# A change to a kernel

A Trainium2 kernel in raw Bass. Each change is traced through the code before it is run; then its result is given, and at the end why.

## The inputs

From the reference program:

~~~python
D_MODEL = 1024
BATCH = 1
SEQ = 512
DEPTH = 1
NSA_HEADS = 8
NSA_KV_GROUPS = 2
NSA_GROUP = NSA_HEADS // NSA_KV_GROUPS
NSA_HEAD_DIM = 64
ROPE_DIM = NSA_HEAD_DIM // 4
ROPE_THETA = 500000.0
CMP_BLOCK = 32
CMP_STRIDE = 16
CMP_HIDDEN = 256
SLC_BLOCK = 64
SLC_TOPK = 16
WINDOW = 512
Q_BLOCK = 128
RET_HEADS = 4
RET_QK_DIM = 128
RET_V_DIM = 256
RET_CHUNK = 128
RET_ROPE_THETA = 10000.0
D_FF = 2816
CONV_WIDTH = 3
EPS = 1e-6
NEG = -1e30
NSA_Q_W = NSA_HEADS * NSA_HEAD_DIM
NSA_KV_W = NSA_KV_GROUPS * NSA_HEAD_DIM
RET_QK_W = RET_HEADS * RET_QK_DIM
RET_V_W = RET_HEADS * RET_V_DIM
IN_SPLITS = (NSA_Q_W, 6 * NSA_KV_W, 3 * NSA_HEADS, RET_QK_W, RET_QK_W, RET_V_W, RET_V_W, 2 * D_MODEL)
IN_PROJ_W = sum(IN_SPLITS)
DEPTH_2 = 2
CHUNK = 64
PLE_DIM = 256
MIX_WIDTH = D_MODEL // 2
POOL_WINDOWS = (2, 4, 8, 16)
POOL_GROUPS = len(POOL_WINDOWS)
POOL_GROUP_DIM = MIX_WIDTH // POOL_GROUPS
ATTN_HEADS = 4
ATTN_HEAD_DIM = MIX_WIDTH // (2 * ATTN_HEADS)
N_BRANCHES = 3
def setup_inputs(seed=0):
    out = dict(first_inputs(seed))
    for name, value in second_inputs(seed + 1).items():
        if name != "x":
            out[name + "_2"] = value
    return out
def setup_inputs(seed=0):
    import zlib
    import numpy as np
    out = dict(_drawn_inputs(seed))
    spreads = {}
    factors = {'cmp_pe_k': 200.0,
     'cmp_pe_v': 8.0,
     'ret_gn_w': 6.121,
     'norm_ffn_w': 2.694,
     'ffn_conv_b': 4.808,
     'lam_k1_2': 5.075,
     'norm_ple_g_2': 3.775}
    for name, (base, spread) in spreads.items():
        noise = np.random.default_rng([zlib.crc32(name.encode()), seed]).standard_normal(out[name].shape)
        drawn = base * np.exp(spread * noise) if base else spread * noise
        out[name] = jnp.asarray(drawn.astype(out[name].dtype))
    for name, factor in factors.items():
        out[name] = (out[name] * factor).astype(out[name].dtype)
    return out
~~~

## The kernel

This version passes the check below. Parts that the changes do not touch are left out, as marked.

~~~python
from contextlib import ExitStack, contextmanager
import numpy as np
import concourse.bass as bass
from concourse import mybir
F32 = mybir.dt.float32
F32R = mybir.dt.float32r
ALU = mybir.AluOpType
ACT = mybir.ActivationFunctionType
AX = mybir.AxisListType
P = 128
S = 512
QT = S // P
D = 1024
# ... lines 14 to 19 left out
HEADS, KVG, DH = 8, 2, 64
CMP_BLOCK, CMP_STRIDE, CMP_HIDDEN = 32, 16, 256
NCMP = (S - CMP_BLOCK) // CMP_STRIDE + 1
ROPE_DIM, ROPE_THETA = DH // 4, 500000.0
RH, RDK, RDV, RET_THETA = 4, 128, 256, 10000.0
# ... lines 25 to 40 left out
U_YA = U_RET + RH * RET_UNITS
# ... lines 42 to 62 left out
PAR_N = max(C1_N, C2_N)
K_ID, K_ONE, K_BD, K_CAUSAL, K_CHUNK = 0, 128, 256, 384, 512
K_CMPA = 640
K_CMPM = K_CMPA + QT * NCMP
# ... lines 67 to 73 stand in the diff
    def __init__(self, start=0):
        self.base, self.k = start, 0
    def now(self):
        return self.base + self.k
    def due(self, n=1):
        self.k += n
        return self.now()
    def up(self, n=1):
        self.k += n
        return n
@contextmanager
def repeat(eng, n, rises):
    start = [(t.base, t.k) for t, _ in rises]
    with eng.Fori(0, n) as i:
        for (t, rise), (base, k) in zip(rises, start):
            t.base, t.k = base + i * rise + k, 0
        yield i
        for m, (t, rise) in enumerate(rises):
            assert t.k == rise, (f"count {m} of the loop", t.k, rise)
    for (t, rise), (base, k) in zip(rises, start):
        t.base, t.k = base, k + n * rise
def build(nc, stream, xT, tab, decay, rope, par1, par2, pT, out):
    ctx = ExitStack()
    with ctx:
        def sb(name, shape, dt=F32):
            return ctx.enter_context(nc.sbuf_tensor(name, shape, dt))
        def sem(name):
            return ctx.enter_context(nc.semaphore(name))
        bank = [ctx.enter_context(nc.psum_tensor(f"bank{i}", [P, S], F32)) for i in range(2)]
        both = ctx.enter_context(nc.psum_tensor("both", [P, 2 * S], F32))
        bank += [both[:, 0:S], both[:, S:2 * S]]
        bank += [ctx.enter_context(nc.psum_tensor(f"bank{i}", [P, S], F32)) for i in range(4, 8)]
        scores = both[:, :].rearrange("p (e s) -> p e s", e=2)
        b_s0, b_s1, b_cmp, b_o, b_r0, b_r1 = bank[2:8]
# ... lines 108 to 112 left out
        y_hi = sb("y_hi", [P, 12, S], F32R)
        y_lo = sb("y_lo", [P, 12, S], F32R)
# ... lines 115 to 125 left out
        pt = sb("pt", [P, 2, S])
# ... lines 127 to 131 left out
        ones2 = cst[:, K_BD:K_BD + P]
        tile_a, tile_b, tile_d = ta[:, 16:], tb[:, 16:], td[:, 16:]
        eps = small[:, 60:61]
        decay_t = h[:, 0:4, :]
# ... lines 136 to 143 stand in the diff
        at = 6 * S + 1280
        kc = w1(at, 32)
        vc = w1(at + 32, P)
        gn = w1(at + 160, QT * 24).rearrange("p (i c) -> p i c", c=24)
        gates = small[:, 28:52].rearrange("p (i c) -> p i c", c=6)
        hid = w1(at + 256, 128).rearrange("p (k c) -> p k c", c=64)
        hidden_rows = (tile_c, tile_b)
# ... lines 151 to 157 stand in the diff
                 .rearrange("p (m g c) -> p m g c", g=2, c=NCMP) for i in range(2)]
        xc = rp[:, 0:992].rearrange("p (m g c) -> p m g c", g=2, c=NCMP)
        qn = w1(0, 4 * S).rearrange("p (h s) -> p h s", s=S)
        kn = w1(4 * S, 4 * S).rearrange("p (h s) -> p h s", s=S)
# ... lines 162 to 191 left out
        to_transpose = sem("to_transpose")
# ... lines 193 to 200 left out
        scores_ready = sem("scores_ready")
        max_ready = sem("max_ready")
        exp_ready = sem("exp_ready")
        probs_ready = sem("probs_ready")
        probs_transposed = sem("probs_transposed")
# ... lines 206 to 211 stand in the diff
        vector_step = sem("vector_step")
        out_stored = sem("out_stored")
        table_loaded = sem("table_loaded")
        wait_placed = sem("wait_placed")
        block = ctx.enter_context(nc.Block())
        def conv_unit_slot(j):
            return (j // 2) % 2, slice((j % 2) * UNIT, (j % 2 + 1) * UNIT)
# ... lines 219 to 239 left out
        def _(pool):
            def lo_part(u, j):
                s, cols = conv_unit_slot(j)
                pool.wait_ge(hi_done, u + 1)
                for q in range(LO_PARTS):
                    part = slice(cols.start + q * UNIT // LO_PARTS, cols.start + (q + 1) * UNIT // LO_PARTS)
                    pool.tensor_tensor(w_lo[:, s, part], raw[:, s, part], w_hi[:, s, part],
                                       ALU.subtract).then_inc(lo_done, 1)
# ... lines 248 to 252 left out
            with pool.Fori(0, RH) as t:
# ... lines 254 to 268 left out
                hi, lo = (y[:, bass.ds(t * 2, 2), :] for y in (y_hi, y_lo))
                pool.tensor_copy(hi, rg).then_inc(output_rounded, 1)
                pool.wait_ge(output_rounded, t + 1)
                pool.tensor_tensor(lo, rg, hi, ALU.subtract).then_inc(y_tile_ready, 2)
# ... lines 273 to 295 left out
        def _(act):
            def hi_part(u0, j):
                g4 = u0 + (j // 4) * 4
                j %= 4
                s, cols = conv_unit_slot(j)
# ... lines 301 to 303 left out
                act.activation(w_hi[:, s, cols], raw[:, s, cols], ACT.Copy).then_inc(hi_done, 1)
# ... lines 305 to 308 left out
            sump, root = Count(), Count()
            mx, ex = Count(), Count()
            gelu = Count()
            ptp, ptr, pv = Count(), Count(), Count()
# ... lines 313 to 316 left out
            def tile_root(dst, src, scale, load=True):
# ... lines 318 to 320 left out
                act.activation(dst, src, ACT.Sqrt, bias=eps, scale=scale)\
                    .then_inc(root_ready, root.up())
# ... lines 323 to 352 left out
            for j in range(CMP_UNITS):
                if j in (4, 7):
                    load_table(ACT.Gelu_apprx_tanh)
                    kv = j // 6
                    act.wait_ge(evac, U_CMP + kv * 4 + 8)
# ... lines 358 to 368 left out
            def copy_transposed(parts):
                act.wait_ge(values_added, pv.due())
                act.wait_ge(probs_transposed, ptp.due())
                for dst, src in parts:
                    ins = act.activation(dst, src, ACT.Copy)
                ins.then_inc(probs_copied, ptr.up())
# ... lines 375 to 399 left out
            for j in range(YB_UNITS):
                ahead(U_YB, j)
                if j % 2 == 0:
                    act.wait_ge(evac, U_YB + j + 5)
                    act.activation(tile_a, tile_a, ACT.Sigmoid).then_inc(activated, res.up())
# ... lines 405 to 420 left out
            with repeat(act, LAYERS, [(pre, 1), (res, 33), (mx, 16), (ex, 16), (ptp, 16), (ptr, 16),
# ... lines 422 to 472 left out
                with repeat(act, 3, [(res, 8)]) as br:
                    for half in range(2):
                        for j in range(6):
                            ub = ul + L_MERGE + br * 12
                            ahead(ub, half * 6 + j)
                            if j < 4:
                                act.wait_ge(evac, ub + (half * 6 + j + 5))
# ... lines 480 to 494 left out
        def _(pe):
            pe.sem_inc(unit_done, 4)
            pe.sem_inc(values_added, 1)
            a_rdy, y_rdy = Count(), Count()
            sums, sump = Count(), Count()
            tin, tout = Count(), Count()
            cx, cp = Count(), Count()
            score, prb, ptp, ptr, pv = (Count() for _ in range(5))
            ofree = Count()
            rin, rps, rfree = Count(), Count(), Count()
            def product(dst, w, rhs_hi, rhs_lo, nk, first=None, start=True, stop=True):
                s, c0 = w
                for k in range(nk):
                    if first is not None:
                        first(k)
                    cols = slice(c0 + k * P, c0 + (k + 1) * P)
# ... lines 511 to 515 left out
            def unit(u0, j, lag, dsts, rhs, nk, first=None, start=True, stop=True):
                s, cols = conv_unit_slot(j)
                pe.wait_ge(lo_done, u0 * LO_PARTS + (j + 1) * LO_PARTS)
                pe.wait_ge(evac, u0 + (j + 5 - lag))
                hi, lo = rhs
# ... lines 521 to 532 left out
            def square_sum(dst=None, w=None, src=None):
                pe.wait_ge(squares_ready, sums.due())
# ... lines 535 to 537 left out
            def transposes(dst, src, n=QT):
                pe.wait_ge(to_transpose, tin.due())
# ... lines 540 to 552 left out
            def x_tile(k):
                if k > 0:
                    pe.wait_ge(x_square_ready, k)
                    pe.matmul(b_r1[:, :], ones, m[:, k - 1, :], start=k == 1, stop=False,
                              skip_group_check=True)
                next_a(k)
            for j in range(NSA_UNITS):
                unit(0, j, 4, [bank4(j)], a_op(), 8 if j < 11 else 1, x_tile if j == 0 else None)
                if j == 0:
                    pe.wait_ge(x_square_ready, KD)
                    pe.matmul(b_r1[:, :], ones, m[:, KD - 1, :], start=False, stop=True,
                              skip_group_check=True).then_inc(square_sum_done, sump.up())
# ... lines 565 to 570 left out
            def hidden_unit(kv, q):
                j = kv * 4 + q
                s, cols = conv_unit_slot(j)
                pe.wait_ge(lo_done, (U_CMP + j + 1) * LO_PARTS)
                if q == 0:
                    pe.wait_ge(evac, U_CMP + 3 + kv)
                dst = bank[kv][0:KVG * NCMP, 0:CMP_HIDDEN]
                for k in range(4):
                    w = slice(cols.start + k * CMP_HIDDEN, cols.start + (k + 1) * CMP_HIDDEN)
                    x_hi, x_lo = (x[kv][:, 4 * q + k].rearrange("p g c -> p (g c)") for x in (xc_hi, xc_lo))
# ... lines 581 to 584 left out
            def hidden_transposes(kv):
                pe.wait_ge(gelu_ready, cx.due())
                for k in range(2):
                    ins = pe.transpose(b_cmp[:, k * 64:k * 64 + KVG * NCMP],
                                       hidden_rows[kv][0:KVG * NCMP, k * P:(k + 1) * P],
                                       ident[0:KVG * NCMP, 0:KVG * NCMP])
                ins.then_inc(transposed, tout.up())
            def compress(kv):
                pe.wait_ge(hidden_ready, kv + 1)
                w2 = par[:, C1_W2 + kv * 128:C1_W2 + (kv + 1) * 128].rearrange("p (k d) -> p k d", d=DH)
                for g in range(KVG):
                    for k in range(2):
                        hc = hid[:, k, g * NCMP:(g + 1) * NCMP]
                        if kv == 0:
                            ins = pe.matmul(b_r0[g * DH:(g + 1) * DH, 0:NCMP], w2[:, k, :], hc,
                                            start=k == 0, stop=k == 1)
                        else:
                            ins = pe.matmul(b_r1[0:NCMP, g * DH:(g + 1) * DH], hc, w2[:, k, :],
# ... lines 603 to 608 left out
            for q in range(4):
                hidden_unit(1, q)
                if q == 1:
                    hidden_transposes(0)
# ... lines 613 to 619 stand in the diff
                pe.wait_ge(to_transpose, tin.due())
                def ret_scores(a, dst):
                    pe.matmul(dst[:, 0:S - a * P], rk[:, a * P:(a + 1) * P], rq[:, a * P:S],
                                     start=True, stop=True).then_inc(product_ready, rps.up())
                def ret_transposes(dst, src):
                    pe.wait_ge(retention_input_ready, rin.due())
                    for a in range(QT):
                        ins = pe.transpose(dst[:, a * P:(a + 1) * P], src[:, a * P:(a + 1) * P], ident)
                    ins.then_inc(product_ready, rps.up())
                def ret_values(e, dst):
                    at = 0
                    for a in range(QT):
                        n = S - a * P
                        ins = pe.matmul(dst[:, a * P:S], rv[:, a, e * P:(e + 1) * P], rp[:, at:at + n],
                                        start=a == 0, stop=a == QT - 1, skip_group_check=True)
                        at += n
                    ins.then_inc(product_ready, rps.up())
                def attention_scores(j):
# ... lines 638 to 648 stand in the diff
                        pe.transpose(b_s0[:, a * P:(a + 1) * P], prob[:, 0, a * P:(a + 1) * P], ident)
                        pe.transpose(b_s1[:, a * P:(a + 1) * P], prob[:, 1, a * P:(a + 1) * P], ident)
                    pe.transpose(b_cmp[0:NCMP, 0:P], pc[:, 0:NCMP], ident)\
# ... lines 652 to 668 stand in the diff
                        pe.wait_ge(retention_input_ready, rin.due())
                        ret_scores(0, b_r0)
                        ret_scores(1, b_r1)
                    if j == 3:
                        pe.wait_ge(product_read, rfree.due())
                        ret_transposes(b_r0, tile_c)
                        pe.wait_ge(product_read, rfree.due())
                        ret_scores(2, b_r1)
                    if j == 4:
                        pe.wait_ge(product_read, rfree.due())
                        ret_scores(3, b_r0)
                        pe.wait_ge(product_read, rfree.due())
                        ret_transposes(b_r1, tile_b)
                    if j == 5:
                        pe.wait_ge(product_read, rfree.due(2))
                        ret_values(0, b_r0)
                        ret_values(1, b_r1)
                    if j == 6:
                        pe.wait_ge(product_read, rfree.due(2))
                        pe.wait_ge(retention_input_ready, rin.due())
                        pe.matmul(b_r0[:, :], ones, tile_c, start=True, stop=True)\
                            .then_inc(product_ready, rps.up())
# ... lines 691 to 696 left out
                for j in range(RET_UNITS):
# ... lines 698 to 700 left out
                    pe.wait_ge(probs_copied, ptr.due())
# ... lines 702 to 707 left out
                    unit(u0, j, 2, [bank4(2 * j), bank4(2 * j + 1)], rhs, nk, first if j == 0 else None)
            def singles(u0, n, rhs, nk=8, first=None, lags=(), normed=False):
                for j in range(n):
                    unit(u0, j, lags[j] if j < len(lags) else 4, [bank4(j)], rhs, nk,
# ... lines 712 to 718 stand in the diff
                    pe.wait_ge(y_tile_ready, y_rdy.due(RH * 2))
                unit(U_YB, j, first_lags[j] if j < 3 else 4, [bank4(j)],
                     a_op() if j % 2 == 0 else y_op(), 8)
            merged = [8, 9, 10, 11, 4, 5, 6, 7]
            singles(U_MIX, MIX_UNITS, ((lambda k: y_hi[:, merged[k], :]), (lambda k: y_lo[:, merged[k], :])),
# ... lines 724 to 726 left out
            for c in FFN_CHUNKS:
                with repeat(pe, c // 2 - done // 4, []) as b:
# ... lines 729 to 733 left out
            with repeat(pe, LAYERS, [(a_rdy, 24), (y_rdy, 54), (sums, 15), (sump, 15), (tin, 4),
                                     (tout, 4), (rin, 4), (rps, 4), (score, 16), (prb, 16),
                                     (ptp, 16), (ptr, 16), (pv, 16), (ofree, 4)]) as layer:
                ul = layer * L_UNITS + U_L
                def value_transposes(j):
                    result_transposes(ul, j, (b_cmp, b_o)[j % 2], kn[:, j, :])
# ... lines 740 to 743 left out
                def attention_scores(s):
                    hd, i = s // QT, s % QT
                    n = (i + 1) * P
                    if i == 0:
                        pe.wait_ge(retention_input_ready, rin.due())
                    for e, dst in enumerate((b_s0, b_s1)):
                        rows = slice(64 * e, 64 * (e + 1))
                        ins = pe.matmul(dst[:, 0:n], qn[rows, hd, i * P:(i + 1) * P],
                                        kn[rows, hd, 0:n], start=True, stop=True)
                    ins.then_inc(scores_ready, score.up())
                def attention_values(s):
                    hd, i = s // QT, s % QT
                    pe.wait_ge(probs_ready, prb.due())
                    for a in range(i + 1):
                        ins = pe.transpose(b_cmp[:, a * P:(a + 1) * P], prob[:, 0, a * P:(a + 1) * P], ident)
                    ins.then_inc(probs_transposed, ptp.up())
                    if s < 15:
                        attention_scores(s + 1)
                    pe.wait_ge(probs_copied, ptr.due())
                    if i == 0:
                        pe.wait_ge(attention_out_read, ofree.due())
                    for a in range(i + 1):
                        ins = pe.matmul(b_o[:, i * P:(i + 1) * P], vn[:, hd, a, :],
                                        pt[:, 0, a * P:(a + 1) * P], start=a == 0, stop=a == i,
                                        skip_group_check=True)
                    ins.then_inc(values_added, pv.up())
# ... lines 770 to 784 left out
                def mixed(slot, k):
# ... lines 786 to 791 left out
                    if 2 <= slot <= 5:
                        pe.wait_ge(to_transpose, tin.due())
                        g = slot - 2
                        pe.matmul(b_r1[:, :], par[:, C2_POOLW + g * P:C2_POOLW + (g + 1) * P],
                                  (tile_b, tile_d)[POOLED[g]], start=True, stop=True)\
                            .then_inc(product_ready, rps.up())
# ... lines 798 to 804 left out
                with repeat(pe, 3, [(y_rdy, 1)]) as br:
                    ub = ul + L_MERGE + br * 12
                    for half in range(2):
                        for j in range(4):
                            unit(ub, half * 6 + j, [2, 3, 3, 4][j], [bank4(j)], a_op(), 8)
                        if half == 0:
                            pe.wait_ge(y_tile_ready, y_rdy.due())
                        for j in range(2):
                            unit(ub, half * 6 + 4 + j, 3 - j, [bank4(2 * j), bank4(2 * j + 1)],
                                 ((lambda k: y_hi[:, bass.ds(br * 4 + k, 1), :].rearrange("p a s -> p (a s)")),
                                  (lambda k: y_lo[:, bass.ds(br * 4 + k, 1), :].rearrange("p a s -> p (a s)"))), 4)
# ... lines 816 to 820 left out
                with repeat(pe, 3, [(y_rdy, 8)]) as c:
# ... lines 822 to 830 left out
        def _(dve):
            V = dve
            V.sem_inc(evac, 4)
            V.sem_inc(attention_out_read, 1)
            steps = Count()
            a_rdy, y_rdy = Count(), Count()
            pre, res, root = Count(), Count(), Count()
            sums = Count()
            tin, tout = Count(), Count()
# ... lines 840 to 846 stand in the diff
            def leave(u0, j, ins):
                ins.then_inc(evac, 1)
                V.wait_ge(evac, u0 + (j + 5))
            def arrive(u0, j):
# ... lines 851 to 855 left out
            def split(at, src):
                V.tensor_copy(y_hi[:, at, :], src).then_inc(vector_step, steps.up())
                V.wait_ge(vector_step, steps.now())
                V.tensor_tensor(y_lo[:, at, :], src, y_hi[:, at, :], ALU.subtract)\
                    .then_inc(y_tile_ready, y_rdy.up())
                V.wait_ge(y_tile_ready, y_rdy.now())
            def norm_tile(k, g_col, last):
                operand_tile(k, g_col)
                square_tile(k, last)
            def operand_tile(k, g_col):
# ... lines 866 to 869 left out
                V.scalar_tensor_tensor(out=a_lo[:, k, :], in0=h[:, k, :], scalar=g,
                                                in1=a_hi[:, k, :], op0=ALU.mult, op1=ALU.subtract)\
                                                    .then_inc(a_tile_ready, a_rdy.up())
                V.wait_ge(a_tile_ready, a_rdy.now())
            def square_tile(k, last, tmp=tile_a):
# ... lines 875 to 877 left out
                if k:
                    ins = V.tensor_tensor(ssum[:, :], ssum[:, :], tmp, ALU.add)
                    if last:
                        ins.then_inc(squares_ready, sums.up())
                        V.wait_ge(squares_ready, sums.now())
# ... lines 883 to 885 left out
            def rms():
                V.wait_ge(root_ready, root.due())
                V.reciprocal(rstd[:, :], rstd[:, :]).then_inc(vector_step, steps.up())
                V.wait_ge(vector_step, steps.now())
            def rope_in(src, u0, j, swap):
                scaled(tile_a, src, u0, j)
                V.sem_inc(wait_placed, 1)
                V.stream_shuffle(tile_b, tile_a, swap).then_inc(vector_step, steps.up())
            def rope_out(dst, cos, sin):
                V.wait_ge(vector_step, steps.now())
                V.tensor_tensor(tile_b, tile_b, sin, ALU.mult).then_inc(vector_step, steps.up())
                V.tensor_tensor(tile_a, tile_a, cos, ALU.mult).then_inc(vector_step, steps.up())
                V.wait_ge(vector_step, steps.now())
                return V.tensor_tensor(dst, tile_a, tile_b, ALU.add)
            V.memset(small[:, :], 0.0).then_inc(vector_step, steps.up())
# ... lines 901 to 906 stand in the diff
            V.wait_ge(first_gain_landed, 16)
            for k in range(KD):
                V.wait_ge(x_tile_landed[k], 16)
                operand_tile(k, C1_MIX)
# ... lines 911 to 915 left out
            for kv in range(2):
                scaled(tile_a, bank4(kv), 0, kv)
                t16 = tile_a.rearrange("p (c r) -> p c r", r=CMP_STRIDE)
                for g in range(KVG):
                    for par_ in range(2):
                        for half in range(2):
                            src = t16[g * DH:(g + 1) * DH, half:half + NCMP, par_::2]
                            V.tensor_copy(xc[par_ * DH:(par_ + 1) * DH, 8 * half:8 * half + 8, g, :],
# ... lines 924 to 926 left out
                pe_ = par[:, C1_PE + 16 * kv:C1_PE + 16 * kv + 16]
                xf = xc.rearrange("p m g c -> p m (g c)")
                V.tensor_tensor(xf, xf, pe_.unsqueeze(2).to_broadcast([P, 16, 2 * NCMP]), ALU.add)\
                    .then_inc(vector_step, steps.up())
                V.wait_ge(vector_step, steps.now())
                V.tensor_copy(xc_hi[kv], xc).then_inc(vector_step, steps.up())
                V.wait_ge(vector_step, steps.now())
                V.tensor_tensor(xc_lo[kv], xc, xc_hi[kv], ALU.subtract)\
                    .then_inc(y_tile_ready, y_rdy.up())
# ... lines 936 to 949 stand in the diff
                    values(3)
            scaled(prob[:, 0, :], bank4(10), 0, 10)
            arrive(0, 11)
            leave(0, 11, V.tensor_copy(small[:, 21:22], bank4(11)[:, 0:1]))
            V.wait_ge(transposed, tout.due())
            V.tensor_copy(gn, b_r0[:, :].rearrange("p (i c) -> p i c", c=P)[:, :, 0:24])\
                .then_inc(to_activate, pre.up())
            V.wait_ge(to_activate, pre.now())
            def hidden_in(kv):
                arrive(U_CMP, kv * 4 + 3)
                V.tensor_copy(hidden_rows[kv][0:KVG * NCMP, 0:CMP_HIDDEN],
                              bank[kv][0:KVG * NCMP, 0:CMP_HIDDEN]).then_inc(evac, 4)
                V.wait_ge(evac, U_CMP + kv * 4 + 8)
            def hidden_out(kv):
                V.wait_ge(transposed, tout.due())
                V.tensor_copy(hid[:, :, 0:KVG * NCMP],
                              b_cmp[:, 0:128].rearrange("p (k c) -> p k c", c=64)[:, :, 0:KVG * NCMP])\
                    .then_inc(hidden_ready, 1)
                V.wait_ge(hidden_ready, kv + 1)
# ... lines 969 to 972 left out
            V.tensor_copy(kc[:, 0:NCMP], b_r0[:, 0:NCMP]).then_inc(vector_step, steps.up())
            hidden_out(1)
            V.wait_ge(compressed, cp.due())
            V.tensor_copy(vc[0:NCMP, :], b_r1[0:NCMP, 0:P]).then_inc(vector_step, steps.up())
            V.wait_ge(activated, res.due())
            def maxima(i, mask, scale, cmp=0):
                n = (i + 1) * P
                V.wait_ge(scores_ready, score.due())
                diag = scores[:, :, i * P:n]
                V.tensor_tensor(diag, diag, mask.unsqueeze(1).to_broadcast([P, 2, P]), ALU.add)\
                    .then_inc(vector_step, steps.up())
                if cmp:
                    V.tensor_tensor(b_cmp[:, 0:NCMP], b_cmp[:, 0:NCMP],
                                    cst[:, K_CMPA + i * NCMP:K_CMPA + (i + 1) * NCMP], ALU.add)\
# ... lines 987 to 990 left out
                if cmp:
                    V.tensor_reduce(small[:, 8:9], b_cmp[:, 0:NCMP], AX.X, ALU.max)\
# ... lines 993 to 995 left out
                V.tensor_scalar(small[:, 0:b], small[:, 8:8 + b], -scale, None, ALU.mult)\
                    .then_inc(max_ready, mx.up())
                V.wait_ge(max_ready, mx.now())
            causal = cst[:, K_CAUSAL:K_CAUSAL + P]
# ... lines 1000 to 1006 stand in the diff
                    V.tensor_copy(gates[:, :, 3 * g:3 * g + 3], gn[:, :, bass.ds(t * 3 + 12 * g, 3)])\
                        .then_inc(vector_step, steps.up())
                V.wait_ge(vector_step, steps.now())
            def step_maxima(j):
                maxima(j % QT, causal, DH ** -0.5, cmp=1)
            def step_probs(t, j):
# ... lines 1013 to 1018 left out
                V.scalar_tensor_tensor(out=pc[:, 0:NCMP], in0=pc[:, 0:NCMP], scalar=small[:, 12:13],
                                       in1=cst[:, K_CMPM + i * NCMP:K_CMPM + (i + 1) * NCMP],
# ... lines 1021 to 1024 left out
                V.tensor_scalar(pc[:, 0:NCMP], pc[:, 0:NCMP], gate[0], None, ALU.mult)\
                    .then_inc(vector_step, steps.up())
                V.tensor_scalar(prob[:, 1, 0:n], prob[:, 1, 0:n], small[:, 14:15], gate[2],
                                ALU.mult, ALU.mult).then_inc(probs_ready, prb.up())
                V.wait_ge(probs_ready, prb.now())
            def unit_in(t, j):
# ... lines 1031 to 1034 left out
                elif j in (2, 3):
                    dst = tile_c if j == 2 else tile_b
                    scaled(dst, src, u0, j)
                    V.tensor_copy(small[:, 20:21], dst[:, 0:1])\
                        .then_inc(retention_input_ready, rin.up())
                    V.wait_ge(retention_input_ready, rin.now())
                elif j in (4, 7):
                    scaled(row_tile(m, t * 2 + (j - 4) // 3), src, u0, j)
# ... lines 1043 to 1045 left out
            def decayed(t, a, src):
                n = S - a * P
                V.wait_ge(product_ready, rps.due())
                V.tensor_tensor(rp[:, p_at[a]:p_at[a + 1]], src[:, 0:n], row_tile(decay_t, t)[:, 0:n],
                                ALU.mult).then_inc(product_read, rfree.up())
                V.wait_ge(product_read, rfree.now())
            def value_rows(e, src):
                V.wait_ge(product_ready, rps.due())
# ... lines 1054 to 1067 stand in the diff
                    V.reciprocal(tile_c[:, 0:S // 2], tile_c[:, 0:S // 2])\
                        .then_inc(vector_step, steps.up())
                    return
                V.wait_ge(vector_step, steps.now())
# ... lines 1072 to 1075 left out
            def outputs_in():
                V.wait_ge(product_ready, rps.due(2))
                V.tensor_copy(rq, b_r0[:, :]).then_inc(product_read, rfree.up())
                V.wait_ge(product_read, rfree.now())
                V.tensor_copy(rk, b_r1[:, :]).then_inc(product_read, rfree.up())
                V.wait_ge(product_read, rfree.now())
                V.tensor_tensor(tile_c, rq, rk, ALU.add).then_inc(retention_input_ready, rin.up())
                V.wait_ge(retention_input_ready, rin.now())
            def slot(t, j, last=None):
                step_maxima(j)
                if j == 7 and last is None:
                    next_query(t + 1)
                if j == 3:
                    V.wait_ge(y_tile_ready, y_rdy.now())
                if j > 0 and j != 6:
                    unit_in(t, j - 1)
                elif j == 0 and last is not None:
# ... lines 1093 to 1099 stand in the diff
                    rope_out(rq, rope_cr, rope_sr).then_inc(vector_step, steps.up())
                if j == 2:
                    rope_out(rk, rope_cr, rope_sr).then_inc(retention_input_ready, rin.up())
                    V.wait_ge(retention_input_ready, rin.now())
                if last is not None and j < 2:
                    inverse_root(last, j)
                if j == 3:
                    decayed(t, 0, b_r0)
                    decayed(t, 1, b_r1)
                if j == 4:
                    value_rows(0, b_r0)
                    decayed(t, 2, b_r1)
                if j == 5:
                    decayed(t, 3, b_r0)
# ... lines 1114 to 1117 left out
                if j == 7:
                    V.wait_ge(product_ready, rps.due())
                    if last is not None:
# ... lines 1121 to 1123 left out
                    for o in (rq, rk):
                        V.scalar_tensor_tensor(out=o, in0=b_r0[:, :], scalar=-1.0 / RDV, in1=o,
                                               op0=ALU.mult, op1=ALU.add)\
                            .then_inc(vector_step, steps.up())
                    V.wait_ge(vector_step, steps.now())
                    V.tensor_tensor(tile_a, rq, rq, ALU.mult).then_inc(vector_step, steps.up())
                    V.tensor_tensor(ssum[:, :], rk, rk, ALU.mult).then_inc(vector_step, steps.up())
                    V.wait_ge(vector_step, steps.now())
                    V.tensor_tensor(ssum[:, :], ssum[:, :], tile_a, ALU.add)\
                        .then_inc(squares_ready, sums.up())
                    V.wait_ge(squares_ready, sums.now())
                    if last is None:
                        next_gates(t + 1)
            next_query(0)
            next_gates(0)
# ... lines 1139 to 1145 stand in the diff
                for j in range(3):
                    slot(t + 1, j, t)
# ... lines 1148 to 1154 stand in the diff
            V.wait_ge(output_gated, 2 * RH)
            V.tensor_copy(small[:, 20:21], rq[:, 0:1]).then_inc(tables_used, 1)
            V.wait_ge(to_activate, pre.now())
            V.wait_ge(activated, res.due(2))
# ... lines 1159 to 1167 left out
            for n in range(KD):
                scaled(tile_a, bank4(2 * n), U_YB, 2 * n)
                V.wait_ge(activated, res.due())
                arrive(U_YB, 2 * n + 1)
                leave(U_YB, 2 * n + 1, V.tensor_tensor(tile_b, bank4(2 * n + 1), tile_a, ALU.mult))
                V.tensor_tensor(m[:, n, :], m[:, n, :], tile_b, ALU.add)\
# ... lines 1174 to 1182 left out
            def residual(u0, j, n, g_col=None):
                arrive(u0, j)
                leave(u0, j, V.tensor_tensor(h[:, n, :], bank4(j), h[:, n, :], ALU.add))
# ... lines 1186 to 1194 left out
            for c in FFN_CHUNKS:
                with repeat(V, c // 2, [(steps, 14), (pre, 2), (res, 2), (y_rdy, 2)]) as b:
                    for j in range(2):
# ... lines 1198 to 1223 left out
                        hi = y_hi[:, bass.ds(yt, 1), :].rearrange("p a s -> p (a s)")
                        V.tensor_copy(hi, tile_d).then_inc(vector_step, steps.up())
# ... lines 1226 to 1249 left out
            with repeat(V, LAYERS, [(steps, N_LAYER), (a_rdy, 24), (y_rdy, 54), (pre, 1), (res, 33),
# ... lines 1251 to 1277 left out
                V.tensor_scalar(small[:, 18:19], small[:, 17:18], small[:, 16:17], linit,
                                     ALU.subtract, ALU.subtract).then_inc(vector_step, steps.up())
# ... lines 1280 to 1292 left out
                def qk_in(j):
                    x, sq = value[j % 2], square[j % 2]
                    scaled(x, bank4(j), ul + L_QK, j)
                    V.tensor_tensor(sq, x, x, ALU.mult).then_inc(squares_ready, sums.up())
                    V.wait_ge(squares_ready, sums.now())
                def qk_out(j):
                    x, root_tile = value[j % 2], square[j % 2]
                    V.wait_ge(root_ready, root.due())
# ... lines 1301 to 1306 left out
                    if j % 2:
                        ins.then_inc(retention_input_ready, rin.up())
                        V.wait_ge(retention_input_ready, rin.now())
                    else:
                        ins.then_inc(vector_step, steps.up())
                def head_inverse(c, parts=2):
                    if c == 0:
                        V.wait_ge(root_ready, root.due())
                    cols = slice(c * S // parts, (c + 1) * S // parts)
                    V.reciprocal(ssum[:, cols], ssum[:, cols]).then_inc(vector_step, steps.up())
# ... lines 1317 to 1325 left out
                def step_probs(s):
# ... lines 1327 to 1333 left out
                    V.scalar_tensor_tensor(out=prob[:, 0, 0:n], in0=prob[:, 0, 0:n],
                                                  scalar=small[:, 12:13], in1=prob[:, 1, 0:n],
                                                  op0=ALU.mult, op1=ALU.add)\
                                                      .then_inc(probs_ready, prb.up())
                    V.wait_ge(probs_ready, prb.now())
                def pooled_out(g):
                    V.wait_ge(product_ready, rps.due())
# ... lines 1341 to 1351 left out
                def mix(j):
                    if j < 4:
# ... lines 1354 to 1369 left out
                        V.tensor_tensor(y[:, 16:32], y[:, 16:32], ta[:, 16:32], ALU.subtract)\
                            .then_inc(to_transpose, tin.up())
                        V.wait_ge(to_transpose, tin.now())
# ... lines 1373 to 1397 left out
                def attention_out():
                    V.wait_ge(values_added, pv.due(4))
                    V.tensor_copy(tile_c, b_o[:, :]).then_inc(attention_out_read, ofree.up())
                    V.wait_ge(attention_out_read, ofree.now())
                    V.wait_ge(attention_out_read, ofree.now())
                    V.tensor_tensor(ssum[:, :], tile_c, tile_c, ALU.mult)\
                        .then_inc(squares_ready, sums.up())
                    V.wait_ge(squares_ready, sums.now())
# ... lines 1406 to 1511 left out
def _tables():
# ... lines 1513 to 1518 left out
    half = ROPE_DIM // 2
# ... lines 1520 to 1533 left out
    for hd in range(RH):
        gamma = 1.0 - 2.0 ** (-5.0 - hd)
        decay[:, hd] = np.where(dist >= 0, gamma ** np.maximum(dist, 0), 0.0) * RDK ** -0.5
    cst = np.zeros((P, K_N), f)
    cst[:, K_ID:K_ID + P] = np.eye(P)
# ... lines 1539 to 1541 left out
    q, k = np.arange(P)[:, None], np.arange(P)[None, :]
    cst[:, K_CAUSAL:K_CAUSAL + P] = np.where(k <= q, 0.0, NEG)
    cst[:, K_CHUNK:K_CHUNK + P] = np.where(k // 64 <= q // 64, 0.0, NEG)
    for i in range(QT):
        seen = CMP_STRIDE * np.arange(NCMP)[None, :] + CMP_BLOCK - 1 <= i * P + q
        cst[:, K_CMPA + i * NCMP:K_CMPA + (i + 1) * NCMP] = np.where(seen, 0.0, NEG)
        cst[:, K_CMPM + i * NCMP:K_CMPM + (i + 1) * NCMP] = seen
    for g, w in enumerate(POOL_WINDOWS):
        cst[:, K_CNT + 16 * g:K_CNT + 16 * (g + 1)] = 1.0 / np.minimum(np.arange(16) + 1, w)
    return cst, decay.astype(f), rope
def _unit(w, tiles):
    out = np.zeros((P, 8, P), np.float32)
    for at, (k, n) in enumerate(tiles):
        part = w[k * P:(k + 1) * P, n * P:(n + 1) * P]
        out[:, at, :part.shape[1]] = part
    return out.reshape(P, UNIT)
def _full(w, n, k0=0, nk=8):
    return _unit(w, [(k0 + k, n) for k in range(nk)])
def _cols(w, tiles):
    return np.asarray(w).reshape(tiles, P).T
def _stream(x):
    units = []
    w = x["w_in"][0]
    at = np.cumsum([0, 512, 768, 24, 512, 512, 1024, 1024, 2048])
    q_nsa, kv, g_nsa, q_ret, k_ret, v_ret, g_ret, g_m = (w[:, a:b] for a, b in zip(at[:-1], at[1:]))
    heads = q_nsa.reshape(D, HEADS, DH)
    q_nsa = np.concatenate([heads[:, [t, HEADS // 2 + t]].reshape(D, P) for t in range(4)], axis=1)
# ... lines 1569 to 1575 stand in the diff
    for hd in range(RH):
        units += [_full(q_ret, hd), _full(k_ret, hd), _full(v_ret, 2 * hd), _full(v_ret, 2 * hd + 1)]
        units += [_full(g_m, 2 * hd), _full(g_ret, 2 * hd), _full(g_ret, 2 * hd + 1), _full(g_m, 2 * hd + 1)]
    def two(w, j, nk):
        return _unit(w, [(k, 2 * j + o) for o in range(2) for k in range(nk)])
    rows = x["w_nsa_branch"][0].reshape(HEADS, DH, D)
    w_nsa = np.concatenate([rows[[t, HEADS // 2 + t]].reshape(P, D) for t in range(4)])
    units += [two(w_nsa, j, 4) for j in range(4)]
    for n in range(KD):
        units += [_full(g_m, 8 + n), _full(x["w_ret_branch"][0], n)]
    units += [_full(x["w_mix_out"][0], n) for n in range(KD)]
    up, down, t0 = x["w_ffn_up"][0], x["w_ffn_down"][0], 0
    for c in FFN_CHUNKS:
        for b in range(c):
            units += [_full(up, t0 + b), _full(up, FT + t0 + b)]
        units += [_full(down, n, t0, c) for n in range(KD)]
        t0 += c
    for i in range(LAYERS):
# ... lines 1594 to 1596 left out
        units += [_full(v, n) for n in range(4)]
        for n in range(4):
            units += [_full(q, n), _full(k, n)]
        units += [_full(a, n) for n in range(4)]
        for n in range(4):
            units += [_full(cx, n), _full(cc, n)]
        units += [_full(cb, n) for n in range(4)]
        for br, wo in enumerate(("w_pool_out_2", "w_conv_out_2", "w_attn_out_2")):
            for half in range(2):
                units += [_full(gates, br * 8 + half * 4 + n) for n in range(4)]
                units += [two(x[wo][i], half * 2 + j, 4) for j in range(2)]
# ... lines 1608 to 1626 left out
    for kv, (pe, w2) in enumerate((("cmp_pe_k", "cmp_w2_k"), ("cmp_pe_v", "cmp_w2_v"))):
# ... lines 1628 to 1666 left out
~~~

## The check

Each version is built for the chip and then run in the instruction-level simulator with its race detector on. The run must end, and the outputs must be finite and agree with the reference within bounds. A version can fail by a data race, a semaphore race, a deadlock, NaN or inf, wrong values, a read of memory that it has not written, or a refusal by the build. The simulator fills memory that was never written with NaN and refuses most reads of bytes that still belong to an earlier tile.

## Change 1, to the kernel above

~~~diff
--- before.py
+++ after.py
@@ -67,7 +67,7 @@
 K_CNT = K_CMPM + QT * NCMP
 K_N = K_CNT + PH * 16
 SWAP_NSA = [i + 8 if i < 8 else i - 8 if i < 16 else i for i in range(32)]
-N_RET, N_LAYER = 80, 308
+N_RET, N_LAYER = 85, 308
 POOLED = [1, 0, 1, 0]
 SWAP_RET = [(i + 16) % 32 for i in range(32)]
 class Count:
@@ -136,8 +136,8 @@
         rope_cn, rope_sn, rope_cr, rope_sr = (h[:, 4 + i, :] for i in range(4))
         def w1(at, n):
             return work[:, at:at + n]
-        ks, kw = w1(0, S), w1(S, S)
-        vs, vw = (w1((2 + i) * S, S).rearrange("p (a f) -> p a f", f=P) for i in range(2))
+        k_sw = [w1(g * S, S) for g in range(KVG)]
+        v_sw = [w1((2 + g) * S, S).rearrange("p (a f) -> p a f", f=P) for g in range(KVG)]
         rv = w1(4 * S, 2 * S).rearrange("p (a f) -> p a f", f=RDV)
         rp = w1(6 * S, 1280)
         rg = rp[:, 0:2 * S].rearrange("p (e s) -> p e s", e=2)
@@ -151,7 +151,7 @@
         pc = w1(at + 384, 32)
         ptc = w1(at + 416, P)
         rq, rk = h[:, 4, :], h[:, 5, :]
-        qt = tile_d
+        qt, q_turned = tile_d, m[:, 7, :]
         xc_hi = [y_hi[:, 2 * i:2 * i + 2, :].rearrange("p a s -> p (a s)")[:, 0:992]
                  .rearrange("p (m g c) -> p m g c", g=2, c=NCMP) for i in range(2)]
         xc_lo = [y_lo[:, 2 * i:2 * i + 2, :].rearrange("p a s -> p (a s)")[:, 0:992]
@@ -206,6 +206,7 @@
         probs_copied = sem("probs_copied")
         values_added = sem("values_added")
         attention_out_read = sem("attention_out_read")
+        attention_out_rounded = sem("attention_out_rounded")
         retention_input_ready = sem("retention_input_ready")
         product_ready = sem("product_ready")
         product_read = sem("product_read")
@@ -613,7 +614,7 @@
             compress(0)
             hidden_transposes(1)
             compress(1)
-            with repeat(pe, RH, [(score, 8), (prb, 8), (ptp, 8), (ptr, 8), (pv, 8), (ofree, 1),
+            with repeat(pe, RH, [(score, 8), (prb, 8), (ptp, 8), (ptr, 8), (pv, 8), (ofree, 2),
                                  (rin, 4), (rps, 9), (rfree, 8), (sums, 1), (sump, 1),
                                  (tin, 1)]) as t:
                 u0 = t * RET_UNITS + U_RET
@@ -638,11 +639,13 @@
                     g, i = j // QT, j % QT
                     n = (i + 1) * P
                     rows = slice(g * DH, (g + 1) * DH)
-                    q = qt[rows, i * P:(i + 1) * P]
-                    pe.matmul(b_cmp[:, 0:NCMP], q, kc[rows, 0:NCMP], start=True, stop=True)
-                    pe.matmul(b_s0[:, 0:n], q, ks[rows, 0:n], start=True, stop=True)
-                    pe.matmul(b_s1[:, 0:n], q, kw[rows, 0:n], start=True, stop=True)\
-                        .then_inc(scores_ready, score.up())
+                    cols = slice(i * P, (i + 1) * P)
+                    pe.matmul(b_cmp[:, 0:NCMP], qt[rows, cols], kc[rows, 0:NCMP], start=True, stop=True)
+                    for half, dst in enumerate((b_s0, b_s1)):
+                        at = slice(half * DH, (half + 1) * DH)
+                        ins = pe.matmul(dst[:, 0:n], (q_turned if half != g else qt)[at, cols],
+                                        k_sw[g][at, 0:n], start=True, stop=True)
+                    ins.then_inc(scores_ready, score.up())
                 def attention_transposes(j):
                     pe.wait_ge(probs_ready, prb.due())
                     for a in range(j % QT + 1):
@@ -652,17 +655,16 @@
                         .then_inc(probs_transposed, ptp.up())
                 def attention_values(j):
                     g, i = j // QT, j % QT
-                    rows = slice(g * DH, (g + 1) * DH)
-                    if j == 0:
+                    if i == 0:
                         pe.wait_ge(attention_out_read, ofree.due())
                     col = slice(i * P, (i + 1) * P)
-                    pe.matmul(b_o[rows, col], vc[0:NCMP, rows], ptc[0:NCMP, :], start=True, stop=False,
+                    pe.matmul(b_o[0:DH, col], vc[:, g * DH:(g + 1) * DH], ptc, start=True, stop=False,
                               skip_group_check=True)
                     for a in range(i + 1):
-                        pe.matmul(b_o[rows, col], vs[:, a, rows], pt[:, 0, a * P:(a + 1) * P],
-                                  start=False, stop=False, skip_group_check=True)
-                        ins = pe.matmul(b_o[rows, col], vw[:, a, rows], pt[:, 1, a * P:(a + 1) * P],
-                                        start=False, stop=a == i, skip_group_check=True)
+                        for half in range(2):
+                            rows = slice(half * DH, (half + 1) * DH)
+                            ins = pe.matmul(b_o[rows, col], v_sw[g][:, a, rows], pt[:, half, a * P:(a + 1) * P],
+                                            start=half == 1 and a == 0, stop=a == i, skip_group_check=True)
                     ins.then_inc(values_added, pv.up())
                 def retention_products(j):
                     if j == 2:
@@ -712,7 +714,7 @@
                          first if j == 0 else None)
                     if j == 0 and normed:
                         square_sum()
-            pe.wait_ge(attention_out_read, ofree.now() + 1)
+            pe.wait_ge(attention_out_rounded, KVG * RH)
             pairs(U_YA, YA_UNITS, y_op(8), 4)
             for j in range(YB_UNITS):
                 if j == 1:
@@ -840,7 +842,7 @@
             cp = Count()
             score, mx, ex, prb, pv = (Count() for _ in range(5))
             pv.k = 1
-            ofree = Count(1)
+            ofree, rounded = Count(1), Count()
             rin, rps, rfree = Count(), Count(), Count()
             def bank4(j):
                 return bank[(j + 2) % 4][:, :]
@@ -901,6 +903,8 @@
             V.memset(ta[:, 0:16], 0.0).then_inc(vector_step, steps.up())
             V.memset(tb[:, 0:16], 0.0).then_inc(vector_step, steps.up())
             V.memset(td[:, 0:16], 0.0).then_inc(vector_step, steps.up())
+            V.memset(vc, 0.0).then_inc(vector_step, steps.up())
+            V.memset(ptc, 0.0).then_inc(vector_step, steps.up())
             V.wait_ge(vector_step, steps.now())
             V.memset(eps, EPS).then_inc(to_activate, pre.up())
             V.wait_ge(to_activate, pre.now())
@@ -936,14 +940,14 @@
                 V.wait_ge(y_tile_ready, y_rdy.now())
             def values(j):
                 V.wait_ge(transposed, tout.due())
-                V.tensor_copy((vs, vw)[j - 2], (b_r0, b_cmp)[j - 2][:, :].rearrange("p (a f) -> p a f", f=P))\
+                V.tensor_copy(v_sw[j - 2], (b_r0, b_cmp)[j - 2][:, :].rearrange("p (a f) -> p a f", f=P))\
                     .then_inc(vector_step, steps.up())
             for j in (2, 3):
                 scaled(prob[:, j - 2, :], bank4(j), 0, j)
             values(2)
             V.wait_ge(tables_landed, 32)
             for j in range(4, 10):
-                dst = (ks, kw)[j - 4] if j < 6 else m[:, 3 + j - 6, :]
+                dst = k_sw[j - 4] if j < 6 else m[:, 3 + j - 6, :]
                 rope_in(bank4(j), 0, j, SWAP_NSA)
                 rope_out(dst, rope_cn, rope_sn).then_inc(vector_step, steps.up())
                 if j == 4:
@@ -1000,7 +1004,12 @@
             def row_tile(x, n):
                 return x[:, bass.ds(n, 1), :].rearrange("p a s -> p (a s)")
             def next_query(t):
-                V.tensor_copy(qt, row_tile(m, t + 3)).then_inc(to_transpose, tin.up())
+                q = row_tile(m, t + 3)
+                for g in range(KVG):
+                    V.tensor_copy(q_turned[g * DH:(g + 1) * DH, :], q[(1 - g) * DH:(2 - g) * DH, :])\
+                        .then_inc(vector_step, steps.up())
+                V.tensor_copy(qt, q).then_inc(to_transpose, tin.up())
+                V.wait_ge(vector_step, steps.now())
                 V.wait_ge(to_transpose, tin.now())
             def next_gates(t):
                 for g in range(KVG):
@@ -1054,14 +1063,21 @@
                 V.tensor_copy(rv[:, :, e * P:(e + 1) * P], src[:, :].rearrange("p (a f) -> p a f", f=P))\
                     .then_inc(product_read, rfree.up())
                 V.wait_ge(product_read, rfree.now())
-            def attention_out(t):
-                V.wait_ge(values_added, pv.due(8))
-                hi = row_tile(y_hi, t + 8)
-                V.tensor_copy(hi, b_o[:, :]).then_inc(vector_step, steps.up())
-                V.wait_ge(vector_step, steps.now())
-                V.tensor_tensor(row_tile(y_lo, t + 8), b_o[:, :], hi, ALU.subtract)\
+            def attention_out(t, g):
+                rows = slice(g * DH, (g + 1) * DH)
+                low, out_rows = tile_a[0:DH, :], tile_a[rows, :]
+                V.wait_ge(values_added, pv.due(4))
+                V.tensor_copy(low, b_o[DH:P, :]).then_inc(vector_step, steps.up())
+                V.wait_ge(vector_step, steps.now())
+                V.tensor_tensor(out_rows, b_o[0:DH, :], low, ALU.add)\
                     .then_inc(attention_out_read, ofree.up())
                 V.wait_ge(attention_out_read, ofree.now())
+                hi = row_tile(y_hi, t + 8)[rows, :]
+                V.tensor_copy(hi, out_rows).then_inc(vector_step, steps.up())
+                V.wait_ge(vector_step, steps.now())
+                V.tensor_tensor(row_tile(y_lo, t + 8)[rows, :], out_rows, hi, ALU.subtract)\
+                    .then_inc(attention_out_rounded, rounded.up())
+                V.wait_ge(attention_out_rounded, rounded.now())
             def inverse_root(t, half):
                 if half == 0:
                     V.wait_ge(root_ready, root.due())
@@ -1093,7 +1109,9 @@
                     unit_in(last, 7)
                 step_probs(t, j)
                 if last is not None and j == 0:
-                    attention_out(last)
+                    attention_out(last, 1)
+                if j == 4:
+                    attention_out(t, 0)
                 if last is not None and j == 1:
                     V.wait_ge(output_gated, last * 2 + 2)
                 if j == 1:
@@ -1139,7 +1157,7 @@
             for j in range(3):
                 slot(0, j)
             with repeat(V, RH - 1, [(steps, N_RET), (score, 8), (mx, 8), (ex, 8), (prb, 8), (pv, 8),
-                                    (ofree, 1), (rin, 4), (rps, 9), (rfree, 8), (sums, 1), (root, 1),
+                                    (ofree, 2), (rounded, 2), (rin, 4), (rps, 9), (rfree, 8), (sums, 1), (root, 1),
                                     (res, 1), (y_rdy, 2), (tin, 1)]) as t:
                 for j in range(3, 8):
                     slot(t, j)
@@ -1148,7 +1166,7 @@
             for j in range(3, 8):
                 slot(RH - 1, j, RH - 2)
             unit_in(RH - 1, 7)
-            attention_out(RH - 1)
+            attention_out(RH - 1, 1)
             V.tensor_copy(small[:, 21:22], m[:, 7, 0:1]).then_inc(to_activate, pre.up())
             for half in range(2):
                 inverse_root(RH - 1, half)
@@ -1569,7 +1587,9 @@
     perm = np.concatenate([np.r_[16 * j:16 * j + 16, 64 + 16 * j:80 + 16 * j] for j in range(4)])
     perm = np.concatenate([hd * RDK + perm for hd in range(RH)])
     q_ret, k_ret = q_ret[:, perm], k_ret[:, perm]
-    units += [_full(kv, n) for n in (0, 1, 3, 5, 2, 4)]
+    groups = [np.concatenate([kv[:, s * P + g * DH:s * P + (g + 1) * DH] for s in pair], axis=1)
+              for pair in ((3, 5), (2, 4)) for g in range(KVG)]
+    units += [_full(kv, n) for n in (0, 1)] + [_full(w, 0) for w in groups]
     units += [_full(q_nsa, n) for n in range(4)] + [_full(g_nsa, 0), np.zeros((P, UNIT), np.float32)]
     for w1 in (x["cmp_w1_k"][0], x["cmp_w1_v"][0]):
         units += [_unit(w1, [(4 * q + k, n) for k in range(4) for n in range(2)]) for q in range(4)]
~~~

### Trace

1. The hunks, in order.
 - `N_RET` goes from 80 to 85.
 - `ks, kw, vs, vw` become `k_sw[g]`, `v_sw[g]` at the same offsets of `work`.
 - `q_turned = m[:, 7, :]` is new, and so is the semaphore `attention_out_rounded`.
 - The PE loop's `ofree` rises by 2. Scores use half-row tiles, and values write `b_o[0:DH]` and `b_o[DH:P]` with full-K `vc` and `ptc`.
 - The PE wait before `pairs(U_YA...)` is now on `attention_out_rounded` at 8.
 - DVE gains a `rounded` count and memsets of `vc` and `ptc`. `values` and the rope destinations are renamed.
 - `next_query` makes two more copies. `attention_out(t, g)` works per group through `tile_a`, at slot 4 and slot 0.
 - The DVE repeat list and the tail call change. The stream regroups kv columns.

2. Stream. The old order was column blocks 0, 1, 3, 5, 2, 4. The new list is 0, 1, then for pair (3,5) g=0,1, then for pair (2,4) g=0,1. Units 2 and 3 each hold [block 3 group g | block 5 group g], which are V columns. Units 4 and 5 hold [block 2 | block 4], which are K columns. Each array is 1024 x 128, so `_full(w, 0)` takes it whole. `values(j)` puts units 2 and 3 in `v_sw[0]`, `v_sw[1]`; units 4 and 5 go to `k_sw[j - 4]`. Rope acts on each 64-row half, and the old units also held two 64-wide heads. Contents match the names.

3. Scores operands. Is the right query multiplied? For g=0, half=0 uses `qt[0:64]`, and half=1 uses `q_turned[64:128]`, copied from `q[0:64]` when g=1 in `next_query`. For g=1, half=0 uses `q_turned[0:64]` = `q[64:128]`, and half=1 uses `qt[64:128]`. Both operands of each matmul start on the same partition. Row tiles 0 and 64 write different banks, `b_s0` and `b_s1`, so the row-tile collision on one bank does not arise. `b_cmp` is a third bank.

4. Who else owns `m[:, 7, :]`? It is a square-sum operand at the start (`m[:, KD - 1, :]`), long consumed before `next_query(0)`. Queries occupy m[3] to m[6] (`3 + j - 6`, j=6..9). `unit_in` writes m[2t] and m[2t+1]. For t=3, j=4 it writes m[6], already copied by `next_query(3)` in slot (2,7). For t=3, j=7 it writes m[7], in the tail after slot (3,7), whose `step_maxima` waited for the last scores. A rewrite by `next_query(t + 1)` also follows `step_maxima(7)`. No PE read of `q_turned` is open at either write.

5. Does PE see the two turned copies? PE waits on `to_transpose`, incremented by the later `qt` copy; the turned copies increment only `vector_step`. The Trainium skill's PSUM page states that the VectorE queue is strict FIFO, and `copy_transposed` on ACT relies on the same last-instruction increment. DVE's own waits on both counts follow. The ordering is the same kind as in code that passes.

6. Values and PSUM flags. The cmp matmul starts rows 0:64 in column block i. Half 0 has `start=half == 1 and a == 0` = False, so it accumulates onto cmp. Half 1, a=0 starts rows 64:128. The Trainium skill's PSUM page says a start clears bits over the whole bank but only in the written quadrants. Quadrants 2 and 3 are separate from 0 and 1, so half 1's start leaves the open group intact. Earlier column blocks are complete and keep their data. For i=0 and for i=3 (a=0..3), both groups stop at a == i.

7. Rows 31:128 of `vc` and `ptc` are now read. Both are memset to 0.0 at the start and followed by `V.wait_ge(vector_step, steps.now())`. With `at` = 6S+1280, `vc` is at+32..at+160, `gn` at+160..at+256, `hid` at+256..at+384, `pc` at+384..at+416 and `ptc` at+416..at+544. None overlap, and `xc` ends at column 992 of `rp`. The later copy fills `vc[0:NCMP]`. The ACT copy to `ptc` is left out. If it touched more rows, `vc`'s zeros there would multiply finite scores left in `b_cmp`. No unwritten bytes appear in the printed lines.

8. `attention_out` operands. The copy moves PSUM rows 64:128 to SBUF rows 0:64; such half moves already exist in the `t16` copies. The add takes one PSUM and one SBUF input, both starting at partition 0, and writes rows of group g. For g=0 it is exactly in place, after a wait. The subtraction has both SBUF inputs in the same quadrant. Only one PSUM tensor input occurs per instruction.

9. Is `tile_a` free? Slot 2's `rope_out` reads it last, and slot 7 next writes it, so slot 4 is clear. Slot 7's square is consumed by the `ssum` add, closed by `squares_ready`, so slot 0 is clear. Slot 1's `rope_in` comes after the `attention_out_rounded` wait. Lines of Pool and `unit_in` for j=5,6 are left out, but slots 7 and 1 already overwrite `tile_a`.

10. Counts. `attention_out_read` begins at 1. PE needs 1 at (t=0,j=0), 2 at j=4, 3 at (1,0), and 8 at (3,4). DVE's adds raise it to 2 in slot 4, 3 in slot (1,0), and 9 at the end. The layer loop's first PE wait is 9, met. `values_added` begins at 1 with `pv.k = 1`: DVE waits 5, 9, ..., 33. In a repeat trip (slots 3..7, then 0..2) there is one call for g=0 and one for g=1: `ofree` 2, `rounded` 2, `pv` 8. Steps: the old call had 1, the new pair has 4, and `next_query` adds 2, so 80+3+2 = 85. Total `rounded` is 8 = `KVG * RH`.

11. Could slot 4 deadlock? DVE waits for values 0..3. Before this, in the same slot, `unit_in(t, 3)` already needs PE's unit 3, whose last matmuls are issued after the wait for probs 3. PE's retention products at j=3 need only slot 3's `decayed` calls. Values 4 then need the slot 4 add, which depends on no later PE work. Where `attention_values` sits is left out, but ACT's copy for probs 4 already requires values 3. No cycle forms.

12. Bank `b_o`: DVE reads after values 3 or 7 complete, and the next PE write is behind `if i == 0`. The `pairs` read of y_hi/y_lo 8..11 waits for all eight low-part subtractions, each after its high part.

13. Weighing: no fault was found. The riskiest access is the full 128-partition read of `vc` and `ptc`, closed by the two memsets; next is `m[:, 7, :]`, closed by the score waits before both rewrites. Left-out lines on Pool and ACT leave some doubt. The forecast is a pass.

Verdict before the run: it passes the check (chance of passing: 86 in 100).

### Result

The version passed the check. It also gave the right result on a Trainium2 chip.

## Why change 1 passed

A near version failed with a data race:

~~~text
RaceCondition: Single-core race (core 0)
READ(y_hi) without proper synchronization with prior op WRITE(y_hi) which is DVE instruction #601, but this READ is only synchronized with DVE instructions through #600.
Prior Instruction I-8859 : DVE TensorCopy wait:S[attention_out_read]>=9 out=[dt.float32r@y_hi_set+398848:[[6144, 64], [1, 512]]] in=[dt.float32@ta_set+33808:[[528, 64], [1, 512]]]  update:S[vector_step]++1
[cut]
~~~

From that version to this one:

~~~diff
--- before.py
+++ after.py
@@ -68,5 +68,5 @@
 K_N = K_CNT + PH * 16
 SWAP_NSA = [i + 8 if i < 8 else i - 8 if i < 16 else i for i in range(32)]
-N_RET, N_LAYER = 87, 308
+N_RET, N_LAYER = 85, 308
 POOLED = [1, 0, 1, 0]
 SWAP_RET = [(i + 16) % 32 for i in range(32)]
@@ -207,4 +207,5 @@
         values_added = sem("values_added")
         attention_out_read = sem("attention_out_read")
+        attention_out_rounded = sem("attention_out_rounded")
         retention_input_ready = sem("retention_input_ready")
         product_ready = sem("product_ready")
@@ -714,5 +715,5 @@
                     if j == 0 and normed:
                         square_sum()
-            pe.wait_ge(attention_out_read, ofree.now() + 1)
+            pe.wait_ge(attention_out_rounded, KVG * RH)
             pairs(U_YA, YA_UNITS, y_op(8), 4)
             for j in range(YB_UNITS):
@@ -842,5 +843,5 @@
             score, mx, ex, prb, pv = (Count() for _ in range(5))
             pv.k = 1
-            ofree = Count(1)
+            ofree, rounded = Count(1), Count()
             rin, rps, rfree = Count(), Count(), Count()
             def bank4(j):
@@ -1076,6 +1077,6 @@
                 V.wait_ge(vector_step, steps.now())
                 V.tensor_tensor(row_tile(y_lo, t + 8)[rows, :], out_rows, hi, ALU.subtract)\
-                    .then_inc(vector_step, steps.up())
-                V.wait_ge(vector_step, steps.now())
+                    .then_inc(attention_out_rounded, rounded.up())
+                V.wait_ge(attention_out_rounded, rounded.now())
             def inverse_root(t, half):
                 if half == 0:
@@ -1157,5 +1158,5 @@
                 slot(0, j)
             with repeat(V, RH - 1, [(steps, N_RET), (score, 8), (mx, 8), (ex, 8), (prb, 8), (pv, 8),
-                                    (ofree, 2), (rin, 4), (rps, 9), (rfree, 8), (sums, 1), (root, 1),
+                                    (ofree, 2), (rounded, 2), (rin, 4), (rps, 9), (rfree, 8), (sums, 1), (root, 1),
                                     (res, 1), (y_rdy, 2), (tin, 1)]) as t:
                 for j in range(3, 8):
~~~

The riskiest point is the handoff of attention output to PE before `pairs(U_YA, YA_UNITS, y_op(8), 4)`. In the kernel before the change, `attention_out_read` rose on the `y_lo` subtraction, after the high copy, so PE's wait for 4 + 1 = 5 covered both parts.

Change 1 moves that increment to the earlier add, so that `b_o` is freed sooner. The near version kept `pe.wait_ge(attention_out_read, ofree.now() + 1)`, now 8 + 1 = 9. The last add brings the count to 9 (start 1, eight adds) before `V.tensor_copy(hi, out_rows)` runs. The message fits: I-8859, DVE #601, itself waits for `attention_out_read` >= 9, reads 64 rows of `ta` and writes 64 rows of `y_hi`, while the reader is covered only through #600. The reader is not named; it is likely a PE matmul of `pairs`.

Here each `y_lo` subtraction increments `attention_out_rounded`, after DVE's wait on the high copy, and PE waits for `KVG * RH` = 8, the sum of all eight calls. The rule comes from the code and the message: a wait covers only work up to the instruction that increments its semaphore.

The trace in hindsight. The forecast was right. Step 12 decided it: PE "waits for all eight low-part subtractions, each after its high part". Step 13 ranked `vc` and `ptc` as riskiest and did not name this handoff.

Step 11 is false in "need only slot 3's `decayed` calls": `ret_transposes(b_r0, tile_c)` also waits on `retention_input_ready`, raised by `unit_in(t, 2)` earlier in slot 3, so no cycle follows. Step 11 also rested on left-out lines for PE unit 3 and the place of `attention_values`; step 7 on the unseen ACT copy and the contents of `b_cmp`; step 9 on unseen Pool lines.

The passes in simulator and on the chip settle the doubts about deadlock and finite `ptc` rows for this run.

To carry over. When a change moves a semaphore's increment to an earlier instruction to free a buffer sooner, check every other wait on that semaphore for a reader of what is written after the new increment.
